# A change to a kernel

A Trainium2 kernel in raw Bass. Each change is traced through the code before it is run; then its result is given, and at the end why.

## The inputs

From the reference program:

~~~python
D_MODEL = 1024
BATCH = 1
SEQ = 1024
DEPTH = 1
GRID_W = 64
CTX_LEN = 256
MIX_DIM = D_MODEL
ATT_DIM = MIX_DIM // 2
CONV_DIM = MIX_DIM - ATT_DIM
HEAD_DIM = 64
N_HEADS = ATT_DIM // HEAD_DIM
NA_ROWS = 8
NA_COLS = 16
CONV_WIDTH = 31
D_FF = 4 * D_MODEL
IN_PROJ_DIM = 3 * ATT_DIM + 2 * CONV_DIM
N_MOD = 6
ROPE_BASE = 10000.0
EPS = 1e-6
MEM_LEN = 256
N_HEADS_MLA = 8
QK_NOPE_DIM = 64
QK_ROPE_DIM = 32
QK_HEAD_DIM = QK_NOPE_DIM + QK_ROPE_DIM
V_HEAD_DIM = 64
Q_LORA_RANK = 3 * D_MODEL // 8
KV_LORA_RANK = D_MODEL // 4
MLA_WIDTH = N_HEADS_MLA * V_HEAD_DIM
CONV_WIDTH_2 = D_MODEL // 2
CONV_K = 3
N_HEADS_MEM = 4
MEM_HEAD_DIM = 128
MEM_WIDTH = N_HEADS_MEM * MEM_HEAD_DIM
N_BRANCH = 3
Q_BLOCK = 128
IN_SIZES = (Q_LORA_RANK, KV_LORA_RANK, QK_ROPE_DIM,
            CONV_WIDTH_2, CONV_WIDTH_2, CONV_WIDTH_2,
            MEM_WIDTH,
            MLA_WIDTH, CONV_WIDTH_2, MEM_WIDTH,
            N_BRANCH * D_MODEL)
IN_WIDTH = sum(IN_SIZES)
def setup_inputs(seed=0):
    out = dict(first_inputs(seed))
    for name, value in second_inputs(seed + 1).items():
        if name != "x":
            out[name + "_2"] = value
    return out
def setup_inputs(seed=0):
    import zlib
    import numpy as np
    out = dict(_drawn_inputs(seed))
    spreads = {}
    factors = {'ctx': 2.682,
     'norm1_g': 8.0,
     'norm2_g': 5.147,
     'dw_bias': 8.0,
     'conv_ln_g': 8.0,
     'conv_ln_b': 8.0,
     'rpb': 6.693,
     'b_gate_2': 4.6,
     'q_norm_g_2': 8.0,
     'kv_norm_g_2': 7.921,
     'q_head_g_2': 8.0,
     'k_head_g_2': 8.0,
     'mem_norm_g_2': 8.0,
     'mem_q_g_2': 8.0,
     'mem_k_g_2': 8.0,
     'conv_b_2': 6.959}
    for name, (base, spread) in spreads.items():
        noise = np.random.default_rng([zlib.crc32(name.encode()), seed]).standard_normal(out[name].shape)
        drawn = base * np.exp(spread * noise) if base else spread * noise
        out[name] = __import__('jax').numpy.asarray(drawn.astype(out[name].dtype))
    for name, factor in factors.items():
        out[name] = (out[name] * factor).astype(out[name].dtype)
    return out
~~~

## The kernel

This version passes the check below. Parts that the changes do not touch are left out, as marked.

~~~python
import itertools
from contextlib import ExitStack
import numpy as np
import concourse.bass as bass
from concourse import mybir
F32 = mybir.dt.float32
F32R = mybir.dt.float32r
I32 = mybir.dt.int32
ALU = mybir.AluOpType
ACT = mybir.ActivationFunctionType
AX = mybir.AxisListType.X
P = 128
T = 1024
TT = T // P
HALF = 512
# ... lines 16 to 32 left out
FIRST_COL = [0, 8, 24, 32]
# ... lines 34 to 73 left out
def build(nc, x_t, ctx_t, mem_t, w_ada, w_ada_late, units, small, rope_c, rope_s, na_bias, positions, out, x_spill,
# ... lines 75 to 84 left out
    w_raw = fixed("w_raw", [2, 1024], 0)
# ... lines 86 to 175 left out
    w_diff = place("w_diff", [HALF], 176)
# ... lines 177 to 189 left out
    def sem(name):
        tag, _, what = name.partition("_")
        if tag in SHARED:
            name = f"{SHARED[tag][0]}_{what}"
        if name not in sems:
            sems[name] = nc.alloc_semaphore(name)
        return sems[name]
    def reach(e, name, value):
        tag, _, what = name.partition("_")
        if tag in SHARED:
            kind, before = SHARED[tag]
            value = value + sum(COUNTS.get(f"{t}_{what}", n) for t, n in before)
        e.wait_ge(sem(name), value)
    raw_loaded = [sem("raw_loaded_0"), sem("raw_loaded_1")]
# ... lines 204 to 212 left out
        def add(self, name, n=1):
# ... lines 214 to 220 left out
    def mm3(pe, dst, wh, wl, xh, xl, first, last):
        pe.matmul(dst, wh, xh, start=first, stop=False)
        pe.matmul(dst, wh, xl, start=False, stop=False)
        return pe.matmul(dst, wl, xh, start=False, stop=last)
    def project(pe, use, unit, xh, xl, nk, width=T, m=P, off=0, step=P, wait_k=None, half_done=None, beside=None):
        r, s = use % 2, unit % 2
        pe.wait_ge(unit_split, unit + 1)
# ... lines 228 to 289 left out
    def packed_sums(pe, dst, src, rows=P):
# ... lines 291 to 329 left out
        e.activation(dst, src, ACT.Sqrt, scale=1.0 / n, bias=eps).then_inc(sem(f"{tag}_root"), 1)
# ... lines 331 to 345 left out
    def norm_dve(e, ch, tag, nk, width, src, hi, lo, tmp=tmp, rs=None):
        def low(k):
            reach(e, f"{tag}_hi", k + 1)
            e.tensor_tensor(lo[:, k, 0:width], tmp[:, k % 2, 0:width], hi[:, k, 0:width].bitcast(F32),
                            ALU.subtract).then_inc(sem(f"{tag}_lo"), 1)
# ... lines 351 to 386 left out
    def two_streams(first, n):
        return der[:, 0:96].rearrange("p (two c) -> p c two", two=2)[:, first:first + n]
# ... lines 389 to 411 left out
    def first_norm_dve(e, ch):
        def low(k):
            reach(e, "n1_hi", k + 1)
            e.tensor_tensor(h_lo[:, k], tmp[:, k % 2], h_hi[:, k].bitcast(F32), ALU.subtract).then_inc(sem("n1_lo"), 1)
# ... lines 416 to 482 left out
    def late_pe(e, n):
        reach(e, f"late_ld{n % 2}", 16 * (n // 2 + 1))
        for k in range(KD):
            quarter = slice(32 * (k % 4), 32 * (k % 4) + 32)
            last = e.matmul(late_out[quarter], silu_wide[:, k], w_raw[:, n % 2, k * P:(k + 1) * P], start=(k < 4), stop=(k >= 4))
# ... lines 488 to 884 left out
    def na_dve(e, pos, ch, taps):
# ... lines 886 to 911 left out
        def lo(i):
            j, q = divmod(i, TT)
            reach(e, "na_hi", i + 1)
            e.tensor_tensor(na_out(mixa_lo, j, q), pv[:, 0, 0:P].rearrange("p (r n) -> p r n", n=Q_COLS),
                            na_out(mixa_hi, j, q).bitcast(F32), ALU.subtract).then_inc(sem("na_lo"), 1)
# ... lines 917 to 938 left out
    def v_pair_load(e, j, cs):
        first = FIRST_COL[cs]
        for r in range(4):
            src = v_spill[j].rearrange("(g r c) f -> r c g f", r=4, c=W_GRID)[r, first:first + K_COLS]
# ... lines 943 to 1059 left out
    def out1_dve(e, pos, ch):
# ... lines 1061 to 1084 left out
        def low(i):
# ... lines 1086 to 1088 left out
            e.tensor_tensor(h2_lo[:, k, t], n2_slots[:, i % 4], h2_hi[:, k, t].bitcast(F32), ALU.subtract).then_inc(sem("n2_lo"), 1)
# ... lines 1090 to 1148 left out
    def angle_dve(e, ch, step):
# ... lines 1150 to 1159 left out
        elif step == 1:
            ch(e.tensor_scalar(base, base, par[RR, SMALL["invf"]:SMALL["invf"] + 1], None, ALU.mult))
        elif n == 0:
            ch(e.tensor_scalar(turns, base, 1.0 / TWO_PI, quarter, ALU.mult, ALU.add))
        elif n == 1:
            ch(e.tensor_scalar(turns, turns, magic, magic, ALU.add, ALU.subtract))
        elif n == 2:
# ... lines 1167 to 1169 left out
        elif n == 3:
            ch(e.scalar_tensor_tensor(out=rest, in0=turns, scalar=-c2, in1=rest, op0=ALU.mult, op1=ALU.add))
        elif n == 4:
            ch(e.scalar_tensor_tensor(out=rest, in0=turns, scalar=-c3, in1=rest, op0=ALU.mult, op1=ALU.add))
        elif n == 5:
            ch(e.tensor_scalar(rest, rest, shift, 3.1415925, ALU.add, ALU.min))
        elif n == 6:
            e.tensor_scalar(rest, rest, -3.1415925, None, ALU.max).then_inc(sem("angle"), 1)
    def mlp_pe(e, pos):
        u0, c0 = UNIT0["mlp"], pos.use
        assert c0 % 2 == 0 and u0 % 2 == 0
        def group(g, first):
# ... lines 1182 to 1184 left out
            def unit(n, xh, xl):
# ... lines 1186 to 1193 left out
            if first:
                project_pair_by_halves(e, arrive, h2_hi, h2_lo, lambda h, k: reach(e, "n2_lo", KD * h + k + 1))
            else:
                for f in range(2):
                    unit(f, h2_hi, h2_lo)
            for f in range(2, KD):
                unit(f, h2_hi, h2_lo)
            project_pair(e, lambda n: arrive(KD + n), ff_hi, ff_lo, lambda k: reach(e, "ff_lo", g * 8 + (k + 1)), LATE_LAST)
            for d in range(2, KD):
                unit(KD + d, ff_hi, ff_lo)
# ... lines 1204 to 1207 left out
    def mlp_act(e, pos, ch):
# ... lines 1209 to 1212 left out
        def group(g, first, last):
# ... lines 1214 to 1216 left out
            for f in range(KD):
                if first and f == 6:
# ... lines 1219 to 1228 left out
            for d in range(KD):
                if first and d == 1:
# ... lines 1231 to 1245 left out
    def mlp_dve(e, pos, ch):
        u0, c0 = UNIT0["mlp"], pos.use
        e.sem_inc(sem("nf_acc"), 1)
        def group(g, first, last):
            def low(f):
                reach(e, "ff_hi", g * 8 + (f + 1))
                e.tensor_tensor(ff_lo[:, f], tmp[:, 2 + f % 2], ff_hi[:, f].bitcast(F32), ALU.subtract)\
                    .then_inc(sem("ff_lo"), 1)
            for f in range(KD):
# ... lines 1255 to 1260 left out
                if first:
# ... lines 1262 to 1264 left out
            for d in range(KD):
# ... lines 1266 to 1275 left out
                if last:
                    reach(e, "nu_hi", d + 1)
                    e.scalar_tensor_tensor(out=h2_lo[:, d], in0=x1[:, d], scalar=both_g[:, d:d + 1], in1=h2_hi[:, d].bitcast(F32),
                                           op0=ALU.mult, op1=ALU.subtract).then_inc(sem("nu_lo"), 1)
# ... lines 1280 to 1308 left out
    def n3_dve(e, pos):
        def low(k):
            reach(e, "n3_hi", k + 1)
            e.tensor_tensor(h2_lo[:, k], tmp[:, k % 2], h2_hi[:, k].bitcast(F32), ALU.subtract).then_inc(sem("n3_lo"), 1)
# ... lines 1313 to 1344 left out
    def lat_pe(e, pos):
# ... lines 1346 to 1353 left out
        def unit(j):
# ... lines 1355 to 1357 left out
        for i, (n, k) in enumerate(LAGGED):
# ... lines 1359 to 1373 left out
            elif n == 1:
# ... lines 1375 to 1378 left out
        unit(4)
# ... lines 1380 to 1382 left out
        unit(5)
# ... lines 1384 to 1429 left out
    def k_turn_dve(e, ch, h):
# ... lines 1431 to 1433 left out
        elif step == 1:
            ch(e.stream_shuffle(tmp[r, 1], k_turned[r], SWAP))
        elif step == 2:
            ch(e.tensor_tensor(tmp[r, 1], tmp[r, 1], sin2[r], ALU.mult))
        elif step == 3:
            ch(e.tensor_tensor(k_turned[r], k_turned[r], cos2[r], ALU.mult))
        elif step == 4:
            ch(e.tensor_tensor(k_turned[r], k_turned[r], tmp[r, 1], ALU.add))
    class Head:
        def __init__(self, unit, off, last_of_unit, x, nk, m, rows, made, dst, finish, ready=None, before=None,
                     width=T):
            self.unit, self.off, self.last_of_unit, self.x, self.nk, self.m = unit, off, last_of_unit, x, nk, m
# ... lines 1446 to 1448 left out
    class Heads:
# ... lines 1450 to 1461 left out
        def pe(self, e, pos, meanwhile=None):
            tag = self.tag
            def sums(h):
# ... lines 1465 to 1475 left out
                elif self.heads[h].packed:
# ... lines 1477 to 1486 left out
            for h, head in enumerate(self.heads):
                use = pos.next_use()
                last = project(e, use, head.unit, *head.x, head.nk, width=head.width, m=head.m, off=head.off, step=head.m,
# ... lines 1490 to 1503 left out
        def act(self, e, pos, ch):
            tag = self.tag
            parts = 0
            def root(h):
                reach(e, f"{tag}_ss", h + 1)
                if h >= 2:
                    if self.wide:
                        self.reach_wide(e, h - 2)
                    elif self.heads[h - 2].packed:
# ... lines 1513 to 1518 left out
            for h, head in enumerate(self.heads):
                use = pos.next_use()
                if head.last_of_unit:
                    e.wait_ge(unit_done, head.unit + 1)
# ... lines 1523 to 1536 left out
        def dve(self, e, pos, ch, beside=None):
            tag = self.tag
            def finish(h):
# ... lines 1540 to 1542 left out
                elif packed:
# ... lines 1544 to 1683 left out
    def mla_dve(e, pos, ch):
        def low(h, n):
            full, high, below = ((q_h, q_hi, q_lo), (k_h, k_hi, k_lo))[n]
            reach(e, "qk_hi", 2 * h + n + 1)
            e.tensor_tensor(below[:, h], full[:, h], high[:, h % 2].bitcast(F32), ALU.subtract).then_inc(sem("qk_lo"), 1)
# ... lines 1689 to 1752 left out
    def gate_dve(e, pos, ch, tag, src=None):
        for j in range(4):
# ... lines 1755 to 1760 left out
            e.tensor_tensor(o_lo[:, j], tmp[:, 2 + j % 2], o_hi[:, j].bitcast(F32), ALU.subtract).then_inc(sem(f"{tag}_lo"), 1)
# ... lines 1762 to 1788 left out
    def branch_dve(e, pos, ch, b, first=False, behind=None):
        u0 = UNIT0[f"br{b}"]
        for p in range(4):
            gates = [pos.next_use(), pos.next_use()]
            for dd in range(2):
# ... lines 1794 to 1800 left out
                dst = y[:, d] if first else tmp[:, dd]
                e.tensor_tensor(dst, region[:, use % 2], tmp[:, dd], ALU.mult).then_inc(free[use % 2], 1)
                e.wait_ge(free[use % 2], use // 2 + 1)
                if first:
# ... lines 1805 to 1810 left out
    def far_dve(e, ch, k):
# ... lines 1812 to 1814 left out
        def made(slot, a, b):
            e.tensor_tensor(far_f32[:, slot], far_f32[:, a], far_f32[:, b], ALU.subtract).then_inc(sem("far_made"), 1)
# ... lines 1817 to 1823 left out
        for n, (which, slot) in enumerate(FAR_ORDER):
            reach(e, "far_hi", 3 * k + n + 1)
            e.tensor_tensor(far_lo[which][:, k], far_f32[:, slot], far_hi[which][:, k].bitcast(F32), ALU.subtract)\
# ... lines 1827 to 1832 left out
    def last_far_dve(e, ch):
        near, far = slice(0, HALF), slice(HALF, T)
        def low(k):
            reach(e, "far_hi", 12 + k + 1)
            e.tensor_tensor(h2_lo[:, k, far], far_f32[:, 2 * (k % 2)], h2_hi[:, k, far].bitcast(F32), ALU.subtract)\
                .then_inc(sem("far_lo"), 1)
        e.wait_ge(unit_done, UNIT0["br0"] + 11)
        for k in range(4):
# ... lines 1841 to 1845 left out
            e.tensor_tensor(far_f32[:, a], far_f32[:, a], far_f32[:, a + 1], ALU.subtract).then_inc(sem("far_made"), 1)
# ... lines 1847 to 1857 left out
    chunk_done, chunk_ready = sem("chunk_done"), sem("chunk_ready")
    first_copy, second_sum, near_end = sem("first_copy"), sem("pair_sum"), sem("near_end")
    class Pair:
        def __init__(self, unit, chunk, number, banks, before):
            self.unit, self.c, self.n, self.banks, self.before = unit, chunk, number, banks, before
        def done(self, j):
            return self.c + j + 1
# ... lines 1865 to 1867 left out
    pairs, parts = [], []
    for n in range(8):
        pairs.append(Pair(UNIT0["cv"] + 2 * n, 7 * n, n, wide_banks[n % 2], n - 2 if n >= 2 else None))
    for p in range(4):
        pairs.append(Pair(UNIT0["br1"] + 3 * p, 56 + 9 * p, 8 + p, wide_banks[0], 6 if p == 0 else 7 + p))
# ... lines 1873 to 1875 left out
    LAST_PAIR_END = pairs[-1].done(6)
    first_copy_t, second_t, third_t = (sums[:, i] for i in range(3))
    def chunk_of(c):
        return (slice(None), c // 2 % 2, slice(c % 2 * HALF, c % 2 * HALF + HALF))
    near_x, far_x = slice(0, HALF), slice(HALF, T)
    SIDES = [(h2_hi[:, 0:4, near_x], h2_lo[:, 0:4, near_x]), (far_hi[1], far_lo[1]), (far_hi[0], far_lo[0]), (far_hi[2], far_lo[2]),
             (h2_hi[:, 4:8, near_x], h2_lo[:, 4:8, near_x]), (h2_hi[:, 4:8, far_x], h2_lo[:, 4:8, far_x]),
             (h2_hi[:, 0:4, far_x], h2_lo[:, 0:4, far_x])]
    BANK = [0, 1, 2, 1, 0, 2, 1]
    def pair_pe(e, pair):
        for j in range(7):
            e.wait_ge(chunk_ready, pair.done(j))
            if j == 0 and pair.before is not None:
                e.wait_ge(second_sum, pairs[pair.before].summed(5))
                e.wait_ge(near_end, pair.before + 1)
            if j == 3:
                e.wait_ge(second_sum, pair.summed(1))
            if j == 4:
                e.wait_ge(first_copy, pair.n + 1)
            if j == 5:
                e.wait_ge(second_sum, pair.summed(3))
            if j == 6:
                e.wait_ge(second_sum, pair.summed(2))
            at, s, cols = chunk_of(pair.c + j)
            wh, wl = w_hi[at, s, cols], w_lo[at, s, cols]
            xh, xl = SIDES[j]
            dst = pair.banks[BANK[j]]
            for k in range(4):
                w = slice(k * P, k * P + P)
                e.matmul(dst, wh[:, w], xh[:, k], start=(j < 3 and k == 0), stop=False, skip_group_check=True)
                e.matmul(dst, wh[:, w], xl[:, k], start=False, stop=False, skip_group_check=True)
                last = e.matmul(dst, wl[:, w], xh[:, k], start=False, stop=(k == 3), skip_group_check=True)
            last.then_inc(chunk_done, 1)
    def part_pe(e, pos, c):
        use = pos.next_use()
        e.wait_ge(chunk_ready, c + 1)
        wait_region(e, use)
        at, s, cols = chunk_of(c)
        wh, wl = w_hi[at, s, cols], w_lo[at, s, cols]
        for lo in (0, HALF):
            t = slice(lo, lo + HALF)
            for k in range(4):
                if c == parts[0] and lo == 0:
                    reach(e, "cv_lo", k + 1)
                w = slice(k * P, k * P + P)
                last = mm3(e, region[:, use % 2, t], wh[:, w], wl[:, w], o_hi[:, k, t], o_lo[:, k, t], k == 0, k == 3)
        last.then_inc(chunk_done, 1)
    def highs_act(e):
        sources = {}
        for pair in pairs:
            s = pair.unit % 2
            sources |= {pair.c: (w_raw[:, s, 0:HALF], 0), pair.c + 1: (w_raw[:, s, 0:HALF], 3), pair.c + 2: (w_raw[:, 1 - s, 0:HALF], 2),
                        pair.c + 3: (w_diff[:], 1), pair.c + 4: (w_raw[:, s, HALF:], 0), pair.c + 5: (w_raw[:, s, 0:HALF], 4),
                        pair.c + 6: (w_raw[:, 1 - s, HALF:], 0)}
            for j in range(7):
                src, step = sources[pair.c + j]
                sources[pair.c + j] = src, step and 4 * pair.n + step, pair.unit + (j == 6)
        for p, c in enumerate(parts):
            u = UNIT0["br1"] + 3 * p + 2
            for dd in range(2):
                sources[c + dd] = w_raw[:, u % 2, dd * HALF:dd * HALF + HALF], 0, u
        at = iter(range(N_CHUNKS))
        def high(upto):
            while high.next < min(upto, N_CHUNKS):
                c = next(at)
                high.next = c + 1
                src, step, u = sources[c]
                if c < 4:
                    e.wait_ge(unit_done, UNIT0["cv"] - 1 + c // 2)
                else:
                    e.wait_ge(chunk_done, c - 3)
                e.wait_ge(raw_loaded[u % 2], 16 * (u // 2 + 1))
                if step:
                    reach(e, "w_sum", step)
                copy(e, w_hi[chunk_of(c)], src).then_inc(sem("chunk_hi"), 1)
        high.next = 0
        return high
    def chunks_pool(e):
        def low(c, src):
            reach(e, "chunk_hi", c + 1)
            e.tensor_tensor(w_lo[chunk_of(c)], src, w_hi[chunk_of(c)].bitcast(F32), ALU.subtract).then_inc(chunk_ready, 1)
# ... lines 1957 to 1980 stand in the diff
            freed(c + 5)
            low(c + 6, a22)
            freed(c + 6)
            if pair.n >= 8:
                p = next(part)
                u = UNIT0["br1"] + 3 * p + 2
                e.wait_ge(raw_loaded[u % 2], 16 * (u // 2 + 1))
                for dd in range(2):
                    low(parts[p] + dd, w_raw[:, u % 2, dd * HALF:dd * HALF + HALF])
                freed(parts[p] + 1)
    def pair_copy_act(e, pair):
        e.wait_ge(chunk_done, pair.done(0))
# ... lines 1993 to 1999 stand in the diff
        a, b, c = pair.banks
        e.wait_ge(first_copy, pair.n + 1)
        e.wait_ge(chunk_done, pair.done(1))
        add(1, second_t, first_copy_t, b)
# ... lines 2004 to 2013 stand in the diff
            if n == 1:
                wait_region(e, pos.use)
                wait_region(e, pos.use + 1)
            pair_pe(e, pairs[n])
    z = z_pad[:, 1:T + 1]
    near_t, far_t = slice(0, HALF), slice(HALF, T)
    def cv_act(e, pos, high):
        for n in range(8):
            j, pair = n // 2, pairs[n]
            high(pair.c + 4)
            pair_copy_act(e, pair)
            high(pair.c + 7)
            if n % 2:
                e.wait_ge(second_sum, pair.summed(3))
                e.activation(z[:, far_t], z[:, far_t], ACT.Silu).then_inc(sem("cv_silu"), 1)
            high(pair.c + 10)
            if n % 2:
                e.wait_ge(second_sum, pair.summed(5))
                e.activation(z[:, near_t], z[:, near_t], ACT.Silu).then_inc(sem("cv_silu"), 1)
            high(pair.c + 11)
            if n % 2:
# ... lines 2035 to 2040 stand in the diff
        for j in range(4):
            w = lambda k: sp_("cw", 1, 3 * j + k)
            first, second = pairs[2 * j], pairs[2 * j + 1]
            def far_far(add):
                if j:
                    reach(e, "cv_hi", j)
                    reach(e, "cv_lo", j)
                add(z[:, far_t])
            def near_far(add):
                add(second_t)
                ch(e.tensor_tensor(z[:, far_t], z[:, far_t], second_t, ALU.mult))
            def far_near(add):
# ... lines 2053 to 2059 stand in the diff
                                          op0=ALU.mult, op1=ALU.add))
            def gate_far(add):
                add(z[:, far_t])
            def base_far(add):
                e.tensor_tensor(res[:, near_t], second.banks[0], res[:, near_t], ALU.mult).then_inc(near_end, 1)
                add(second_t)
# ... lines 2066 to 2072 stand in the diff
            reach(e, "cv_hi", j + 1)
            e.tensor_tensor(o_lo[:, j], z, o_hi[:, j].bitcast(F32), ALU.subtract).then_inc(sem("cv_lo"), 1)
        reach(e, "cv_lo", 4)
    def last_branch_pe(e, pos):
        for p in range(4):
            pair_pe(e, pairs[8 + p])
            if p == 0:
                e.wait_ge(second_sum, pairs[7].summed(5))
                e.wait_ge(near_end, 8)
            for dd in range(2):
                part_pe(e, pos, parts[p] + dd)
    def last_branch_act(e, pos, high):
        for p in range(4):
            pair = pairs[8 + p]
            bias = [sp_("b_gate", 1, 8 + 2 * p + dd) for dd in range(2)]
            def gate(dd, t, i):
                e.wait_ge(second_sum, pair.summed(i))
                e.activation(tmp[:, dd, t], tmp[:, dd, t], ACT.Sigmoid, bias=bias[dd]).then_inc(sem("gate_half"), 1)
            high(pair.c + 4)
            pair_copy_act(e, pair)
            high(pair.c + 7)
            gate(1, far_t, 3)
            e.wait_ge(chunk_done, pair.done(4))
            if p:
                reach(e, "br1_used", 2 * p - 1)
            e.activation(tmp[:, 0, near_t], pair.banks[0], ACT.Sigmoid, bias=bias[0]).then_inc(near_end, 1)
            high(pair.c + 9)
            gate(0, far_t, 4)
            high(pair.c + 10)
            gate(1, near_t, 5)
            high(pair.c + 13)
    def last_branch_dve(e, pos, ch):
        for p in range(4):
# ... lines 2106 to 2111 stand in the diff
                use, d = pos.next_use(), 2 * p + dd
                e.wait_ge(near_end, pair.n + 1)
                reach(e, "gate_half", 3 * p + 2 + dd)
                e.wait_ge(chunk_done, parts[p] + dd + 1)
                e.tensor_tensor(tmp[:, dd], region[:, use % 2], tmp[:, dd], ALU.mult).then_inc(free[use % 2], 1)
                e.wait_ge(free[use % 2], use // 2 + 1)
                e.tensor_tensor(y[:, d], y[:, d], tmp[:, dd], ALU.add).then_inc(sem("br1_used"), 1)
                if p == 3:
                    for k in range(Y_EARLY[dd], Y_EARLY[dd + 1]):
                        y_low(e, k)
        reach(e, "br1_used", 8)
    mem_scale = head_scale
    tmp_m = place("tmp_m", [4, CTX], 80)
    mem_heads = Heads("mh", [
        Head(UNIT0["mkq"] + h, 0, True, (h2_hi, h2_lo), KD, P, P, P, q_mem[:, h], scaled(mq_s)) for h in range(MH)
    ] + [
        Head(UNIT0["mkq"] + MH + h, 0, True, (hm_hi, hm_lo), KD, P, P, P, m_k[:, h], scaled(sp_("mk")),
             ready=(lambda e, k: reach(e, "nm_lo", k + 1)) if h == 0 else None, width=CTX) for h in range(MH)], mem_scale)
    def mem_squares_pool(e):
        reach(e, "mem_ld", 16)
        for k in range(KD):
            if k >= 2:
                reach(e, "mem_sum", 2 * k - 1)
            e.tensor_tensor(mem_sum[:, 0 if k == 0 else 1], mem_sb[:, k], mem_sb[:, k], ALU.mult).then_inc(sem("mem_sum"), 1)
            if k:
                reach(e, "mem_sum", 2 * k)
                e.tensor_tensor(mem_sum[:, 0], mem_sum[:, 0], mem_sum[:, 1], ALU.add).then_inc(sem("mem_sum"), 1)
    def mem_sums_pe(e):
        reach(e, "mem_sum", 2 * KD - 1)
        e.matmul(aux[:, 0:CTX], ones[:], mem_sum[:, 0], start=True, stop=True).then_inc(sem("mem_mm"), 1)
    def mv_pe(e, pos):
        for p in range(2):
            use = pos.next_use()
            wait_region(e, use)
            for half in range(2):
                u = UNIT0["mv"] + 2 * p + half
                e.wait_ge(unit_split, u + 1)
                for t in range(2):
                    dst = region[:, use % 2, t * HALF:t * HALF + 256]
                    for kk in range(4):
                        k = 4 * half + kk
                        xh, xl = hm_hi[:, k, t * P:(t + 1) * P], hm_lo[:, k, t * P:(t + 1) * P]
                        wh, wl = (w[:, u % 2, kk * 256:(kk + 1) * 256] for w in (w_hi, w_lo))
                        e.matmul(dst, xh, wh, start=(k == 0), stop=False)
                        e.matmul(dst, xl, wh, start=False, stop=False)
                        last = e.matmul(dst, xh, wl, start=False, stop=(k == KD - 1))
                last.then_inc(unit_done, 1)
    def mv_act(e, pos):
        for p in range(2):
            use = pos.next_use()
            e.wait_ge(unit_done, UNIT0["mv"] + 2 * p + 2)
            copy(e, m_v[:, :, 256 * p:256 * p + 256],
                 region[:, use % 2].rearrange("p (t c) -> p t c", c=HALF)[:, :, 0:256]).then_inc(free[use % 2], 1)
    def mem_score(e, i, dst):
        h, t = divmod(i, TT)
        return e.matmul(dst[:, 0:CTX], q_mem[:, h, t * P:(t + 1) * P], m_k[:, h], start=True, stop=True)
    mem_att = Attention("ma", MH, CTX, (prob, prob_t), mem_score, lambda i, b: m_v[:, b, P * (i // TT):P * (i // TT) + P],
                        lambda i: (o_mem[:, i % TT, P * (i // TT):P * (i // TT) + P], slice(0, P)))
    def out2_pe(e, pos):
        start_pair(e, pos, UNIT0["out2"], y_hi, y_lo, lambda k: reach(e, "y_lo", k + 1))
        for j in range(2, 8):
            use = pos.next_use()
            project(e, use, UNIT0["out2"] + j, y_hi, y_lo, KD, half_done=sem("out2_part") if j == 7 else None).then_inc(unit_done, 1)
    OUT2_DONE = UNIT0["out2"] - CHUNK_UNITS
    def x3_dve(e, ch, j):
        reach(e, f"x3_ld{j // 4}", 32 if j < 4 else 16)
        ch(e.scalar_tensor_tensor(out=x3[:, j], in0=x3[:, j], scalar=sp_("final", 1, j), in1=rs1_again[:],
                                  op0=ALU.mult, op1=ALU.mult))
    Y_EARLY = [0, 3, KD - 2]
    def y_low(e, k):
        reach(e, "y_hi", k + 1)
        e.tensor_tensor(y_lo[:, k], y[:, k], y_hi[:, k].bitcast(F32), ALU.subtract).then_inc(sem("y_lo"), 1)
    def out2_act(e, pos, ch):
        e.wait_ge(chunk_done, LAST_PAIR_END)
        for h in range(2):
            e.dma_start(x3[:, 4 * h:4 * h + 4], x_spill[:, 4 * h:4 * h + 4]).then_inc(sem(f"x3_ld{h}"), 16)
            if h == 0:
                e.dma_start(rs1_again[:], rs_spill.rearrange("q t -> (q t)").partition_broadcast(P)).then_inc(sem("x3_ld0"), 16)
        for k in range(KD):
            reach(e, "br1_used", k + 1)
# ... lines 2192 to 2214 left out
    with nc.Block() as block:
        @block.sync
        def _(sp):
            def load(u, s):
                sp.dma_start(w_raw[:, s], units[u]).then_inc(raw_loaded[s], 16)
# ... lines 2220 to 2226 left out
            def load_range(a, b):
                with sp.Fori(a // 2, b // 2) as i:
                    for s in range(2):
                        sp.wait_ge(unit_split, i * 2 + (s - 1))
                        sp.dma_start(w_raw[:, s], units[i * 2 + s]).then_inc(raw_loaded[s], 16)
            load_range(2, ATTN_SPLIT)
            def late_load(n):
# ... lines 2234 to 2237 left out
                sp.dma_start(w_raw[:, n % 2], w_ada_late[n]).then_inc(sem(f"late_ld{n % 2}"), 16)
# ... lines 2239 to 2280 left out
        def _(pool):
            def split(i, s, skipped=0):
                pool.wait_ge(raw_loaded[s], i * 16 + 16)
                pool.tensor_tensor(w_hi[:, s], w_raw[:, s], one_col.broadcast_to([P, 1024]), ALU.mult)\
                    .then_inc(sem("hi_split"), 1)
                reach(pool, "hi_split", i * 2 + (s + 1 - skipped))
                pool.tensor_tensor(w_lo[:, s], w_raw[:, s], w_hi[:, s].bitcast(F32), ALU.subtract)\
# ... lines 2288 to 2331 left out
            norm_act(act, ch, "nc", KD, CTX, hc_hi, lambda k: a1c[:, k:k + 1], lambda k: mod_c[:, k:k + 1])
            u_act(act, pos, range(1, 4))
            proj1_act(act, pos, ch)
            na_act(act, pos, ch)
            ln_act(act, pos, ch)
            out1_act(act, pos, ch)
            mlp_act(act, pos, ch)
            nf_act(act, pos, ch)
            n3_act(act, pos)
            lat_act(act, pos, ch)
            reach(act, "rs1_ready", 1)
            for q in range(4):
                act.dma_start(rs_spill[q:q + 1], rs1[32 * q:32 * q + 1]).then_inc(sem("rs1_spill"), 16)
            reach(act, "rs1_spill", 64)
            meet(act, pos)
            qk_heads.act(act, pos, ch)
            uv_act(act, pos, ch)
            reach(act, "hd_sc", 2 * HEADS)
            act.dma_start(mem_sb[:], mem_t).then_inc(sem("mem_ld"), 16)
            mla_act(act, pos, ch)
            meet(act, pos, 3)
            reach(act, "mem_mm", 1)
            root_act(act, "rm", tmp_m[:, 3], aux[:, 0:CTX], D, eps_col)
            norm_act(act, ch, "nm", KD, CTX, hm_hi, lambda k: sp_("memn", 1, k), None, tmp=tmp_m)
            mem_heads.act(act, pos, ch)
            mv_act(act, pos)
            meet(act, pos, 3)
            mem_att.act(act, pos, ch)
            meet(act, pos, 3)
            gate_act(act, pos, ch, "gm", "gmem")
            meet(act, pos, 3)
            branch_act(act, pos, ch, 2)
            meet(act, pos, 3)
            gate_act(act, pos, ch, "ga", "gattn")
            meet(act, pos, 3)
            branch_act(act, pos, ch, 0, lambda p: far_act(act, p))
            last_far_act(act)
            high = highs_act(act)
            high(4)
            meet(act, pos, 3)
            cv_act(act, pos, high)
            meet(act, pos, 3)
            last_branch_act(act, pos, high)
            out2_act(act, pos, ch)
        @block.vector
        def _(dve):
            pos = Pos()
            ch = Chain(dve, "vector_step")
            constants_dve(dve, ch)
            first_norm_dve(dve, ch)
            rms_dve(dve, ch, "rc", CTX, rs=2)
            norm_dve(dve, ch, "nc", KD, CTX, lambda k: ctx_sb[:, k], hc_hi, hc_lo, rs=tmp[:, 2])
            taps = proj1_dve(dve, pos, ch)
            na_dve(dve, pos, ch, taps)
            ln_dve(dve, pos, ch)
            out1_dve(dve, pos, ch)
            mlp_dve(dve, pos, ch)
            nf_dve(dve, pos, ch)
            n3_dve(dve, pos)
            for _ in range(4):
                pos.next_use()
            lat_dve(dve, pos, ch)
            meet(dve, pos)
            qk_heads.dve(dve, pos, ch, beside=k_turn_dve)
            for _ in range(4):
                pos.next_use()
            mla_dve(dve, pos, ch)
            meet(dve, pos, 3)
            rms_dve(dve, ch, "rm", CTX, tmp_m)
            norm_dve(dve, ch, "nm", KD, CTX, lambda k: mem_sb[:, k], hm_hi, hm_lo, tmp_m, tmp_m[:, 3])
            mem_heads.dve(dve, pos, ch)
            pos.next_use(), pos.next_use()
            meet(dve, pos, 3)
            mem_att.dve(dve, pos, ch)
            meet(dve, pos, 3)
            gate_dve(dve, pos, ch, "gm")
            meet(dve, pos, 3)
            branch_dve(dve, pos, ch, 2, first=True)
            meet(dve, pos, 3)
            gate_dve(dve, pos, ch, "ga", o_heads)
            meet(dve, pos, 3)
            branch_dve(dve, pos, ch, 0, behind=lambda p: far_dve(dve, ch, p))
            last_far_dve(dve, ch)
            meet(dve, pos, 3)
            cv_dve(dve, pos, ch)
            meet(dve, pos, 3)
            last_branch_dve(dve, pos, ch)
            out2_dve(dve, pos, ch)
        @block.tensor
        def _(pe):
            pos = Pos()
            def tell():
                pe.drain().then_inc(sem("tensor_stage_end"), 1)
            def ended(n):
                reach(pe, "stage_end", 2 * n)
            reach(pe, "consts", 4)
            proj1_pe(pe, pos)
            na_pe(pe, pos)
            out1_blocks(pe, pos, 1, 0, 3)
            ln_variance_pe(pe)
            out1_blocks(pe, pos, 1, 3, 4)
            out1_blocks(pe, pos, 0, 0, 2)
            ln_spread_pe(pe)
            out1_blocks(pe, pos, 0, 2, 4)
            out1_pe(pe, pos)
            mlp_pe(pe, pos)
            lat_pe(pe, pos)
            qk_heads.pe(pe, pos, meanwhile=lambda: uv_pe(pe, pos))
            mla_pe(pe, pos)
            mem_sums_pe(pe)
            tell()
            mem_heads.pe(pe, pos, meanwhile=lambda: mv_pe(pe, pos))
            tell()
            ended(3)
            mem_att.pe(pe, pos)
            tell()
            reach(pe, "ma_stored", MH * TT)
            gate_pe(pe, pos, "gm", "gmem", o_mem)
            tell()
            branch_pe(pe, pos, 2, "gm_lo")
            tell()
            gate_pe(pe, pos, "ga", "gattn", None)
            tell()
            branch_pe(pe, pos, 0, "ga_lo")
            tell()
            cv_pe(pe, pos)
            tell()
            last_branch_pe(pe, pos)
            out2_pe(pe, pos)
def _blocks(w, nk, m):
    n = w.shape[1] // m
    return w.reshape(nk, P, n, m).transpose(2, 1, 0, 3).reshape(n, P, nk * m)
def _pad(a, width=1024):
    return np.concatenate([a, np.zeros((*a.shape[:-1], width - a.shape[-1]), np.float32)], axis=-1)
def _features(v):
    return np.ascontiguousarray(v.reshape(-1, P).T)
def _weight_units(a):
    w_in, w_in2 = a["w_in"][0], a["w_in_2"][0]
    ua, ub = _blocks(w_in[:, 1536:2048], 8, P), _blocks(w_in[:, 2048:2560], 8, P)
    parts = [np.stack([ub, ua], axis=1).reshape(8, P, 1024)]
    parts += [_blocks(w_in[:, 512:1024], 8, P), _blocks(w_in[:, 1024:1536], 8, P), _blocks(w_in[:, 0:512], 8, P)]
    parts.append(_blocks(a["w_out"][0], 8, P))
    w1, w2 = _blocks(a["w_mlp1"][0], 8, P), a["w_mlp2"][0]
    for g in range(FF_GROUPS):
        parts += [w1[8 * g:8 * g + 8], _blocks(w2[1024 * g:1024 * (g + 1)], 8, P)]
    at = np.cumsum([0, 384, 256, 32, 512, 512, 512, 512, 512, 512, 512, 3072])
    col = lambda i: w_in2[:, at[i]:at[i + 1]]
    pe_cols = np.concatenate([np.zeros((1024, NOPE), np.float32), col(2), col(2)], axis=1)
    parts += [_blocks(col(0), 8, P), _blocks(col(1), 8, P), _blocks(pe_cols, 8, P)]
    uq = a["w_uq_2"][0].reshape(384, HEADS, QK)
    uq = np.concatenate([uq, uq[:, :, 80:96], uq[:, :, 64:80]], axis=2).reshape(384, HEADS * P)
    uq = _blocks(uq, NQL, P)
    parts += [_pad(np.concatenate(list(uq[i:i + 2]), axis=-1))[None] for i in (0, 2, 4, 6)]
    ukv = a["w_ukv_2"][0].reshape(256, HEADS, 128)
    uk = np.concatenate([ukv[:, :, 0:64], np.zeros((256, HEADS, ROPE), np.float32)], axis=2).reshape(256, HEADS * QK)
    uk = _blocks(uk, NKVL, QK)
    parts += [_pad(np.concatenate(list(uk[i:i + 3]), axis=-1))[None] for i in (0, 3, 6)]
    parts.append(_blocks(np.ascontiguousarray(ukv[:, :, 64:128]).reshape(256, 512), NKVL, 512))
    r = _blocks(col(10), 8, P)
    def branch(b, w):
        br = _blocks(w[0], 4, P)
        out = []
        for p in range(4):
            out += [r[8 * b + 2 * p], r[8 * b + 2 * p + 1], np.concatenate([br[2 * p], br[2 * p + 1]], axis=-1)]
        return np.stack(out)
    mkv = a["w_mkv_2"][0].reshape(1024, MH, 2, P)
# ... lines 2498 to 2586 left out
~~~

## The check

Each version is built for the chip and then run in the instruction-level simulator with its race detector on. The run must end, and the outputs must be finite and agree with the reference within bounds. A version can fail by a data race, a semaphore race, a deadlock, NaN or inf, wrong values, a read of memory that it has not written, or a refusal by the build. The simulator fills memory that was never written with NaN and refuses most reads of bytes that still belong to an earlier tile.

## Change 1, to the kernel above

~~~diff
--- before.py
+++ after.py
@@ -1957,24 +1957,17 @@
         def freed(c):
             e.wait_ge(chunk_ready, c + 1)
             e.sem_inc(unit_split, 1)
-        def combine(n, dst, a, b, op):
-            e.tensor_tensor(dst, a, b, op).then_inc(sem("w_sum"), 1)
-            reach(e, "w_sum", n)
         part = iter(range(4))
         for pair in pairs:
             s, c, n = pair.unit % 2, pair.c, 4 * pair.n
             a11, a12, a21, a22 = w_raw[:, s, 0:HALF], w_raw[:, s, HALF:], w_raw[:, 1 - s, 0:HALF], w_raw[:, 1 - s, HALF:]
             e.wait_ge(raw_loaded[s], 16 * (pair.unit // 2 + 1))
             e.wait_ge(raw_loaded[1 - s], 16 * ((pair.unit + 1) // 2 + 1))
-            combine(n + 1, w_diff[:], a11, a21, ALU.subtract)
-            combine(n + 2, a21, a21, a22, ALU.add)
             low(c, a11)
-            e.wait_ge(chunk_ready, c + 1)
-            combine(n + 3, a11, a21, a11, ALU.subtract)
+            reach(e, "w_sum", n + 3)
             low(c + 1, a11)
             low(c + 2, a21)
-            e.wait_ge(chunk_ready, c + 2)
-            combine(n + 4, a11, a12, a11, ALU.subtract)
+            reach(e, "w_sum", n + 4)
             low(c + 3, w_diff[:])
             low(c + 4, a12)
             low(c + 5, a11)
@@ -1993,7 +1986,26 @@
         if pair.n:
             e.wait_ge(second_sum, 5 * pair.n)
         copy(e, first_copy_t, pair.banks[0]).then_inc(first_copy, 1)
-    def pair_dve(e, pair, far_far, far_near, near_far):
+    def sums_dve(e, pair, i):
+        s, c, n = pair.unit % 2, pair.c, 4 * pair.n
+        a11, a12, a21, a22 = w_raw[:, s, 0:HALF], w_raw[:, s, HALF:], w_raw[:, 1 - s, 0:HALF], w_raw[:, 1 - s, HALF:]
+        def combine(k, dst, a, b, op):
+            e.tensor_tensor(dst, a, b, op).then_inc(sem("w_sum"), 1)
+            reach(e, "w_sum", n + k)
+        if i == 0:
+            e.wait_ge(raw_loaded[s], 16 * (pair.unit // 2 + 1))
+            e.wait_ge(raw_loaded[1 - s], 16 * ((pair.unit + 1) // 2 + 1))
+            if pair.n:
+                e.wait_ge(chunk_ready, pairs[pair.n - 1].done(3))
+            combine(1, w_diff[:], a11, a21, ALU.subtract)
+            combine(2, a21, a21, a22, ALU.add)
+        elif i == 1:
+            e.wait_ge(chunk_ready, c + 1)
+            combine(3, a11, a21, a11, ALU.subtract)
+        else:
+            e.wait_ge(chunk_ready, c + 2)
+            combine(4, a11, a12, a11, ALU.subtract)
+    def pair_dve(e, pair, far_far, far_near, near_far, ahead=None):
         def add(i, dst, a, b):
             e.tensor_tensor(dst, a, b, ALU.add).then_inc(second_sum, 1)
             e.wait_ge(second_sum, pair.summed(i))
@@ -2004,10 +2016,16 @@
         e.wait_ge(chunk_done, pair.done(3))
         add(2, third_t, first_copy_t, b)
         far_far(lambda dst: add(3, dst, third_t, c))
+        if ahead:
+            sums_dve(e, ahead, 0)
         e.wait_ge(chunk_done, pair.done(5))
         near_far(lambda dst: add(4, dst, second_t, c))
+        if ahead:
+            sums_dve(e, ahead, 1)
         e.wait_ge(chunk_done, pair.done(6))
         far_near(lambda dst: add(5, dst, first_copy_t, b))
+        if ahead:
+            sums_dve(e, ahead, 2)
     def cv_pe(e, pos):
         reach(e, "far_lo", 16)
         for n in range(8):
@@ -2035,6 +2053,8 @@
                 reach(e, "cv_o", j + 1)
                 copy(e, o_hi[:, j], z).then_inc(sem("cv_hi"), 1)
     def cv_dve(e, pos, ch):
+        for i in range(3):
+            sums_dve(e, pairs[0], i)
         ch(e.memset(z_pad[:, 0:1], 0.0))
         ch(e.memset(z_pad[:, T + 1:T + 2], 0.0))
         res = tmp[:, 0]
@@ -2053,7 +2073,7 @@
                 add(z[:, near_t])
                 e.tensor_tensor(z[:, near_t], first.banks[0], z[:, near_t], ALU.mult).then_inc(near_end, 1)
                 e.wait_ge(near_end, first.n + 1)
-            pair_dve(e, first, far_far, far_near, near_far)
+            pair_dve(e, first, far_far, far_near, near_far, second)
             ch(e.tensor_scalar(res, z_pad[:, 0:T], w(0), sp_("cb", 1, j), ALU.mult, ALU.add))
             for k in (1, 2):
                 ch(e.scalar_tensor_tensor(out=res, in0=z_pad[:, k:k + T], scalar=w(k), in1=res,
@@ -2066,7 +2086,7 @@
                 ch(e.tensor_tensor(res[:, far_t], res[:, far_t], second_t, ALU.mult))
             def gate_near(add):
                 add(z[:, near_t])
-            pair_dve(e, second, gate_far, gate_near, base_far)
+            pair_dve(e, second, gate_far, gate_near, base_far, pairs[2 * j + 2])
             e.wait_ge(near_end, second.n + 1)
             reach(e, "cv_silu", 2 * j + 2)
             e.tensor_tensor(z, res, z, ALU.mult).then_inc(sem("cv_o"), 1)
@@ -2106,6 +2126,8 @@
             pair = pairs[8 + p]
             if p:
                 reach(e, "br1_used", 2 * p)
+                for i in range(3):
+                    sums_dve(e, pair, i)
             pair_dve(e, pair, lambda add: add(tmp[:, 1, far_t]), lambda add: add(tmp[:, 1, near_t]),
                      lambda add: add(tmp[:, 0, far_t]))
             for dd in range(2):
~~~

### Trace

**Step 1. The hunks, in order.**
- `chunks_pool`: the helper `combine` and its four calls go, with the waits `chunk_ready >= c+1` and `>= c+2`. Two waits on `w_sum`, `n+3` and `n+4`, come in. Buffers are `w_raw`, `w_diff`, `w_hi`, `w_lo`.
- `sums_dve` is new: the same four combines on the Vector engine in three groups, touching `w_raw`, `w_diff`, `w_sum`, `raw_loaded`, `chunk_ready`.
- `pair_dve` gains `ahead`, calling groups 0, 1, 2 after sums 3, 4, 5.
- `cv_dve` start: groups 0..2 for `pairs[0]`.
- `cv_dve` first pair: `ahead=second`.
- `cv_dve` second pair: `ahead=pairs[2*j+2]`.
- `last_branch_dve`: for p = 1..3, all three groups run after `br1_used >= 2p`.

**Step 2. Pool's removed waits.** Does Pool still order each read of a sum?
For pair 0, c = 0 and n = 0. `low(0, a11)` reads the raw block. `reach(e, "w_sum", 3)` precedes `low(1, a11)` and `low(2, a21)`. `reach(e, "w_sum", 4)` precedes `low(3, w_diff)`, `low(4, a12)` and `low(5, a11)`. Values 1 and 2 are below 3, so `w_diff` and `a21` are covered. The removed `chunk_ready` waits protected in-place writes of `a11`; they reappear in `sums_dve`, as `chunk_ready >= c+1` before combine 3 and `>= c+2` before combine 4. The ACT copy of the same chunk is ordered too, since `low` waits on `chunk_hi`. The data order holds.

**Step 3. `w_diff` reuse across engines.** Can combine 1 of pair n+1 overwrite `w_diff` while pair n is still reading it?
The line `e.wait_ge(chunk_ready, pairs[pair.n - 1].done(3))` gives c+4 for the old pair, meaning `low(c+3, w_diff)` has finished, and the ACT copy before it. That closes the overwrite.

**Step 4. `a21` against the refill.** Combine 2 of the next pair writes `w_raw[:, 1-s, 0:HALF]`. It waits on both `raw_loaded` values for the new units. Pool frees slots with `freed(c+5)` and `freed(c+6)` only after `w_sum >= n+4`, so all four sums of a pair complete before a refill is allowed. No DMA overlaps a sum.

**Step 5. `w_sum` counts.** Pair 0 gives 1..4, pair 1 gives 5..8, pair 11 gives 45..48. One engine increments, and it waits after each increment. `highs_act` uses `step and 4 * pair.n + step`: pair 1 chunk 8 needs 7. Counts agree, and no two increments can satisfy a wait in different orders.

**Step 6. A middle trip: does the look-ahead block?** Take pair 1 (c = 7) with `ahead = pairs[2]` (c = 14).
Group 0 comes after sum 3 and needs the loads of pair 2, hence `freed(12)` and `freed(13)`. Chunk 13 needs ACT's `high(14)`, which needs `chunk_done >= 10`. PE chunks 7, 8, 9 need no further Vector work. Group 1 waits `chunk_ready >= 15`; ACT's chunk 14 needs `chunk_done >= 11`, and PE's j = 3 needed only `summed(1)`. Group 2 waits `chunk_ready >= 16`; chunk 15 on ACT needs `chunk_done >= 12` and `w_sum >= 11`, which group 1 just supplied. ACT's earlier Silu needs `summed(3)`, already given. This trip runs through.

**Step 7. Boundary to the last branch.** For j = 3, `pairs[8]` exists (12 pairs). ACT's `high(49 + 11)` in `cv_act` already needed those units before the following `meet`, so waiting there for their loads adds no new dependency on that meeting. In `last_branch_act`, `high(pair.c + 13)` needs combine 3 of the next pair. All three gates of p are issued before it, so the Vector engine reaches `gate_half` 3p+3, then `br1_used`, then the sums. With p = 0: chunk 65 is copied by `high(66)`, group 1 waits 66, chunk 66 follows. This passes as well.

**Step 8. The first trip.** What does ACT require before `cv_dve` begins? The program of ACT reads:
`last_far_act(act)`, `high = highs_act(act)`, `high(4)`, `meet(act, pos, 3)`, `cv_act(...)`.
`high(4)` issues the copies of chunks 0, 1, 2, 3. Their sources are `pair.c: (a11, 0)`, `pair.c + 1: (…, 3)`, `+2: (…, 2)`, `+3: (w_diff[:], 1)`. Chunk 0 has step 0 and needs only its unit. Chunk 1 executes `reach(e, "w_sum", 3)`.

Who brings `w_sum` to 3? Before the change Pool did, in its own stream, with nothing of the meeting in front of the combines in the printed body. After it, only `sums_dve(e, pairs[0], i)` inside `cv_dve`. The Vector program is `last_far_dve(dve, ch)`, `meet(dve, pos, 3)`, `cv_dve(dve, pos, ch)`. So the first increment of `w_sum` sits behind the Vector engine's meeting.

**Step 9. Does that meeting need ACT?** The body of `meet` is left out. The printed lines fix its sense: PE's `ended(n)` does `reach(pe, "stage_end", 2 * n)`, two increments per meeting, and PE signals separately on `tensor_stage_end` through `tell()`. ACT and Vector call `meet` in matching places, with 3 where PE has a `tell()`. The two increments per stage therefore belong to ACT and Vector, and a three-party meeting holds Vector until ACT has arrived.

ACT stands at chunk 1, `w_sum` = 0, needing 3, its `meet` behind it in the same in-order stream. Vector stands in `meet`, needing ACT's arrival. Pool completes `low(0, a11)` and stops at `w_sum >= 3`. PE finishes branch 0, tells, then stops at `chunk_ready >= 2` in `pair_pe`. Nothing else increments `w_sum`, so the cycle closes on every schedule.

**Step 10. Remaining legality.** `sums_dve` uses `tensor_tensor` with two SBUF inputs on all 128 partitions, so both start in the same quadrant. No PSUM is involved. The operands are legal on the Vector engine.

**Step 11. Weighing.** The steady-state protocol is sound, and no race or wrong operand appeared. The start is not sound: ACT's `high(4)` before `meet` depends on sums that Vector makes only after the same `meet`. The forecast is a deadlock at entry to the convolution stage; the residual doubt is the unprinted body of `meet`.

Verdict before the run: it deadlocks (chance of passing: 4 in 100).

### Result

The version deadlocked.

~~~text
DeadlockException: Deadlock detected!
simulate(): machine quiescent with 41 timeline(s) still parked — deadlock:
  core 0 I-17824: parked on SemWait { wait: SyncWait { sync_type: semaphore, id: 107, ant_name: Some("chunk_ready"), wait_mode: sem_ge_imm, wait_value: Some(2), wait_reg: None }, receive_overhead_ns: 29 }
  core 0 I-17
~~~

## Trying a fix

Steps 8 and 9 found this fault. The printed wait, `chunk_ready` at least 2, matches PE at `pair_pe` j = 1; the message is cut after it. Chunk 1 needs `w_sum` 3 before Vector's meeting, so the first sums must move ahead of that `meet`, keeping ACT's `high(4)` early.

~~~diff
--- before.py
+++ after.py
@@ -2054,6 +2054,4 @@
                 copy(e, o_hi[:, j], z).then_inc(sem("cv_hi"), 1)
     def cv_dve(e, pos, ch):
-        for i in range(3):
-            sums_dve(e, pairs[0], i)
         ch(e.memset(z_pad[:, 0:1], 0.0))
         ch(e.memset(z_pad[:, T + 1:T + 2], 0.0))
@@ -2435,4 +2433,6 @@
             branch_dve(dve, pos, ch, 0, behind=lambda p: far_dve(dve, ch, p))
             last_far_dve(dve, ch)
+            for i in range(3):
+                sums_dve(dve, pairs[0], i)
             meet(dve, pos, 3)
             cv_dve(dve, pos, ch)
~~~

Before its `meet`, Vector now supplies `w_sum` 1 to 4. Its waits for `chunk_ready` 1 and 2 need only chunks 0 and 1, which `high(4)` and Pool make without the meeting. Counts and buffers stay the same. The risks are an overlap of `w_diff` with an earlier tile in left-out lines, and a later fault that the stall hid; the look-ahead waits recount cleanly through pairs 7, 8 and 9. Chance of passing: 86 in 100.

The patched version passed the check.

The pass confirms that making the first pair's four sums before Vector's `meet` cures the deadlock; the patched version was not run on a chip. All the sums stay on Vector and ACT's `high(4)` stays early. Vector now arrives at that meeting only after pair 0's sums, which wait for two chunks from Pool. ACT's `high(4)` needs only sums 1 to 3 before the meeting; sum 4 could also come after it. The pass does not prove each look-ahead wait by itself.

## Why change 1 failed

A value that one engine needs before a barrier cannot come from an engine that makes it only after the same barrier. The rule follows from the in-order streams in the code. Before the change, Pool made the sums without waiting for this meeting. The Trainium skill's page on debugging hangs names unsatisfiable semaphore waits as a cause of hangs, so a chip would hang too (not run).

The trace in hindsight. The forecast was right. Steps 8 and 9 decided it. Step 8 has one false phrase: chunk 0 "needs only its unit". For c < 4 ACT also executes `e.wait_ge(unit_done, UNIT0["cv"] - 1 + c // 2)`. The cycle at chunk 1 is unaffected. Step 9 rested on the left-out body of `meet`, inferred from `2 * n`; the deadlock and the repair support that reading. The printed wait alone does not name the engine: group 2 of `sums_dve` for pair 0 also waits for `chunk_ready` at least 2. It is the repair, which moves only these sums before the `meet`, that bears the cause out. The patched version's pass also supports the conclusions of steps 2 to 7 for the simulator.

To carry over. When a semaphore's producer moves to another engine that meets its consumer at a barrier, check the first trip: if the consumer waits for the value before the barrier, the producer must make it before the barrier too.
